# A change to a kernel

A Trainium2 kernel in raw Bass. Each change is traced through the code before it is run; then its result is given, and at the end why.

## The inputs

From the reference program:

~~~python
D_MODEL = 1024
BATCH = 1
SEQ = 256
DEPTH = 2
CHUNK = 64
HEAD_DIM = 64
N_Q_HEADS = 8
N_KV_HEADS = 2
ATTN_WIDTH = N_Q_HEADS * HEAD_DIM
KV_WIDTH = N_KV_HEADS * HEAD_DIM
WINDOW = 128
WINDOW_CHUNKS = WINDOW // CHUNK
ROPE_DIM = HEAD_DIM // 4
ROPE_THETA = 500000.0
CONV_WIDTH = D_MODEL // 2
CONV_KERNEL = 31
SSM_WIDTH = D_MODEL // 2
SSM_GROUP = 16
SSM_GROUPS = SSM_WIDTH // SSM_GROUP
SSM_STATE = 64
N_BRANCH = 3
D_FF = -(-8 * D_MODEL // (3 * 256)) * 256
EPS = 1e-6
DT_MIN = 1e-3
DT_MAX = 1e-1
NEG_INF = -1e30
OFF_K = ATTN_WIDTH
OFF_V = OFF_K + KV_WIDTH
OFF_CA = OFF_V + KV_WIDTH
OFF_CB = OFF_CA + CONV_WIDTH
OFF_SU = OFF_CB + CONV_WIDTH
OFF_G = OFF_SU + SSM_WIDTH
IN_WIDTH = OFF_G + N_BRANCH * D_MODEL
kernel_name = "hybrid_swa_conformer_s5_adaln_trunk"
~~~

The reference program's inputs, by name, type and shape:

~~~text
x: float32 [1, 256, 1024]
c: float32 [1, 1024]
positions: int32 [1, 256]
w_mod: float32 [2, 1024, 6144]
b_mod: float32 [2, 6144]
norm1_g: float32 [2, 1024]
w_in: float32 [2, 1024, 5376]
attn_sinks: float32 [2, 8]
w_attn_o: float32 [2, 512, 1024]
conv_dw_w: float32 [2, 31, 512]
conv_dw_b: float32 [2, 512]
conv_ln_g: float32 [2, 512]
conv_ln_b: float32 [2, 512]
conv_pw_w: float32 [2, 512, 1024]
ssm_a_re: float32 [2, 32, 64]
ssm_a_im: float32 [2, 32, 64]
ssm_log_dt: float32 [2, 32]
ssm_b_re: float32 [2, 32, 64, 16]
ssm_b_im: float32 [2, 32, 64, 16]
ssm_c_re: float32 [2, 32, 16, 64]
ssm_c_im: float32 [2, 32, 16, 64]
ssm_d: float32 [2, 512]
ssm_glu_a: float32 [2, 512, 1024]
ssm_glu_b: float32 [2, 512, 1024]
w_out: float32 [2, 1024, 1024]
norm2_g: float32 [2, 1024]
w_ffn_in: float32 [2, 1024, 5632]
w_ffn_out: float32 [2, 2816, 1024]
final_norm_g: float32 [1024]
~~~

## The kernel

This version passes the check below. Parts that the changes do not touch are left out, as marked.

~~~python
from contextlib import ExitStack
import numpy as np
import concourse.bass as bass
from concourse import mybir
ALU = mybir.AluOpType
ACT = mybir.ActivationFunctionType
F32 = mybir.dt.float32
F32R = mybir.dt.float32r
I32 = mybir.dt.int32
AX_X = mybir.AxisListType.X
P = 128
D = 1024
T = 256
DEPTH = 2
DK = D // P
# ... lines 16 to 27 left out
NC = T // STEPS
DFF = 2816
# ... lines 30 to 34 left out
OFF_K, OFF_V, OFF_CA, OFF_CB, OFF_SU, OFF_G = 512, 640, 768, 1280, 1792, 2304
BC = 256
# ... lines 37 to 44 left out
M_SH1, M_SC1, M_G1, M_SH2, M_SC2, M_G2 = 0, 8, 16, 24, 32, 40
# ... lines 46 to 56 left out
NAMES = block_names()
NB = len(NAMES)
AT = {name: i for i, name in enumerate(NAMES)}
PAIRED, SINGLE = ("gs", "ga", "gc", "wo"), ("gla", "glb", "ao", "cp")
TILES = T // P
def n_units(name):
    kind, n = name
    return TILES if kind in SINGLE or kind in PAIRED and n % 2 else 1
# ... lines 65 to 68 left out
def plan_banks():
    bank_of, before, owner = {}, {}, {}
    for l in range(DEPTH):
        owner[4] = owner[5] = ("y", l)
        turn = 0
        for i, (kind, n) in enumerate(NAMES):
            if i in (WIDE.start, WIDE.stop):
                turn = 0
# ... lines 77 to 107 left out
PREP_AT = AT[("fg", 1)]
# ... lines 109 to 118 left out
N_RAW, N_HI, N_LO = 4, 3, 2
AHEAD = 2
# ... lines 121 to 129 left out
        elif i in NEXT_MOD_AT:
# ... lines 131 to 142 left out
    count, slot_of, landed, after = [0] * N_RAW, {}, {}, {}
    owner = [None] * N_RAW
    for n, item in enumerate(items):
# ... lines 146 to 150 left out
ITEMS, SLOT, LANDED, AFTER = plan_loads()
# ... lines 152 to 158 left out
class Steps:
    def __init__(self, sem):
        self.sem, self.n = sem, 0
    def __call__(self, ins):
        self.n += 1
        ins.then_inc(self.sem, 1)
        return self.n
def trunk(nc, A, out):
    with ExitStack() as ctx:
        def sb(name, shape, dt=F32):
            return ctx.enter_context(nc.sbuf_tensor(name, shape, dt))
        def sem(name):
            return ctx.enter_context(nc.semaphore(name))
        bank = [ctx.enter_context(nc.psum_tensor(f"bank{n}", [P, 512], F32)) for n in range(8)]
# ... lines 173 to 176 left out
        raw = [sb(f"raw{n}", [P, 2048]) for n in range(N_RAW)]
        whi = [sb(f"whi{n}", [P, 2048], F32R) for n in range(N_HI)]
        wlo = [sb(f"wlo{n}", [P, 2048], F32R) for n in range(N_LO)]
        x = sb("x", [P, TILES, D])
        h = sb("h", [P, DK, T])
        hhi = sb("hhi", [P, DK, T], F32R)
        hlo = sb("hlo", [P, DK, T], F32R)
        gate = sb("gate", [P, DK, T])
        gates = gate[:, :, :].rearrange("p a b -> p (a b)").rearrange("p (t n) -> p t n", t=TILES)
        bhi = sb("bhi", [P, 4, T], F32R)
        blo = sb("blo", [P, 4, T], F32R)
# ... lines 188 to 193 left out
        prod = sb("prod", [P, 4, T])
        m = gate[:, 4:8, :]
        u_ssm = sb("u_ssm", [P, CT, T])
        ys = u_ssm
        g2 = u_ssm[:, :, :].rearrange("p a b -> p (a b)")
        uc = sb("uc", [P, CT, PAD + T])
        yc = sb("yc", [P, CT, T])
        qT = h[:, 0:4, :]
        kT = sb("kT", [P, T])
        vv = sb("vv", [P, 3, P])
        rtmp = m[:, 0:2, :]
        pr = h[:, 4:6, :].rearrange("p a b -> p (a b)").rearrange("p (t k) -> p t k", t=4)
        pT = h[:, 6:8, :].rearrange("p a b -> p (a b)").rearrange("p (t k) -> p t k", t=4)
# ... lines 207 to 212 stand in the diff
        iota = sb("iota", [P, NC + 8])
        ident = sb("ident", [P, P])
        ones = sb("ones", [P, P])
        rot = sb("rot", [P, P])
# ... lines 217 to 221 left out
        crow = sb("crow", [DK, P])
        vec = [sb(f"vec{l}", [P, VROWS]) for l in range(DEPTH)]
        ldv = [sb(f"ldv{l}", [P, ST]) for l in range(DEPTH)]
        tapv = [sb(f"tapv{l}", [P, CT, TAPS]) for l in range(DEPTH)]
        sink = sb("sink", [P, DEPTH, NQ])
        modv = sb("modv", [P, 48])
        scale1 = sb("scale1", [P, DK])
        scale2 = sb("scale2", [P, DK])
        cact = sb("cact", [P, DK])
        cact32 = sb("cact32", [P, DK, 32])
# ... lines 232 to 244 left out
        mix = blx[:, 0:2048].rearrange("p (t n) -> p t n", t=TILES)
# ... lines 246 to 248 left out
        ss = sb("ss", [P, 2 * TILES])
        rb = sb("rb", [P, TILES])
        rt = sb("rt", [P, TILES])
# ... lines 252 to 258 left out
        s_c, s_const, s_const2, s_x = sem("c_landed"), sem("const_landed"), sem("late_const_landed"), sem("x_landed")
        s_bc = [sem(f"bc_landed{l}") for l in range(DEPTH)]
        s_rows = [sem(f"rows_landed{l}") for l in range(DEPTH)]
        s_land = [sem(f"raw_landed{n}") for n in range(N_RAW)]
        s_hi, s_unit, s_modused = sem("hi_ready"), sem("unit_ready"), sem("mod_weights_used")
        s_lo = {"pool": sem("lo_ready_pool"), "dve": sem("lo_ready_dve")}
        s_dve, s_act = sem("dve_step"), sem("act_step")
        s_out = sem("out_stored")
        ldt_spread, vec_tr, vec_cp, c_tr, silu_c, c_ready = (
# ... lines 268 to 275 stand in the diff
            sem(n) for n in "u_ready z_ready z_used s_ready y_ready y_used ys_hi ys_lo".split())
        qk_ready, rot_ready, rope_ready, vt_ready, v_ready = (
            sem(n) for n in "qk_ready rot_ready rope_ready vt_ready v_ready".split())
        sc_ready, mx_ready, ex_ready, pr_ready, pt_ready, pt_copied, pv_ready, at_copied, at_hi, at_lo = (
            sem(n) for n in "sc_ready mx_ready ex_ready pr_ready pt_ready pt_copied pv_ready at_copied at_hi at_lo".split())
        sigb_ready, uc_ready, conv_ready, csum_ready, mean_ready, cent_ready, csq_ready, cvar_ready, cstd_ready, cnorm_ready, csilu_ready, c_hi, c_lo = (
            sem(n) for n in "sigb_ready uc_ready conv_ready csum_ready mean_ready cent_ready csq_ready cvar_ready cstd_ready cnorm_ready csilu_ready c_hi c_lo".split())
        gate_ready, ao_read, cp_read, glsig_ready, gl_read, gl_mixed = (
            sem(n) for n in "gate_ready ao_read cp_read glsig_ready gl_read gl_mixed".split())
        x_mid, x_next, silu_ready, act_ready, act_hi, act_lo, ffn_sum = (
            sem(n) for n in "x_mid x_next silu_ready act_ready act_hi act_lo ffn_sum".split())
        prep_exp, prep_ang, prep_sin, bc_src, bc_tr, bc_cp, ca_ready, kt_ready, kf_zero, kf_ready = (
            sem(n) for n in "prep_exp prep_ang prep_sin bc_src bc_tr bc_cp ca_ready kt_ready kf_zero kf_ready".split())
        pos_copied, rope_ang, rope_sin, tab_ang, tab_sin, tab_ready = (
            sem(n) for n in "pos_copied rope_ang rope_sin tab_ang tab_sin tab_ready".split())
        fin_ready, fin_act, fin_dve = (
            sem(n) for n in "fin_ready fin_act fin_dve".split())
        w_in, w_ffn_in = A["w_in"], A["w_ffn_in"]
        def by_k(w, l):
# ... lines 295 to 300 stand in the diff
        def small_vectors(eng, l):
            for r0, n, name in ((R_N1, 8, "norm1_g"), (R_N2, 8, "norm2_g"), (R_DWB, 4, "conv_dw_b"),
                                (R_LNG, 4, "conv_ln_g"), (R_LNB, 4, "conv_ln_b"), (R_D, 4, "ssm_d")):
                eng.dma_start(rows[r0:r0 + n, :], A[name][l].rearrange("(r c) -> r c", c=P)).then_inc(s_rows[l], 16)
# ... lines 305 to 313 left out
        def load_x(eng):
            for j in range(2):
                eng.dma_start(x[:, j, :], A["x"][0, j * P:(j + 1) * P, :]).then_inc(s_x, 16)
# ... lines 317 to 319 left out
        def late_constants(eng):
            eng.dma_start(ones[:, :], A["c_ones"]).then_inc(s_const2, 16)
            eng.dma_start(rot[:, :], A["c_rot"]).then_inc(s_const2, 16)
            eng.dma_start(iota[:, :], A["c_iota"]).then_inc(s_const2, 16)
            eng.dma_start(posi, A["positions"].to_broadcast([P, T])).then_inc(s_const2, 16)
            eng.dma_start(sink[:, :, :], A["attn_sinks"].rearrange("(o l) q -> o l q", o=1).to_broadcast([P, DEPTH, NQ])).then_inc(s_const2, 16)
        @block.sync
        def _(sp):
            sp.dma_start(crow[:, :], A["c"].rearrange("b (r c) -> (b r) c", c=P)).then_inc(s_c, 16)
            sp.dma_start(ident[:, :], A["c_ident"]).then_inc(s_const, 16)
            sp.dma_start(consts[:, :], A["c_small"]).then_inc(s_const, 16)
            def main(l, i, dst):
# ... lines 332 to 334 left out
                if kind in ("su", "ca", "cb", "kv"):
                    c0 = {"su": OFF_SU, "ca": OFF_CA, "cb": OFF_CB, "kv": OFF_K}[kind] + BC * n
                    return [(k8, by_k(w_in, l)[:, :, c0:c0 + BC])]
                if kind in PAIRED:
                    w, c0 = (A["w_out"], 0) if kind == "wo" else (w_in, OFF_G + {"ga": 0, "gc": D, "gs": 2 * D}[kind])
                    u, part = divmod(n, 2)
# ... lines 341 to 350 left out
                if kind in ("fg", "fu"):
                    c0 = n * BC + (DFF if kind == "fu" else 0)
                    return [(k8, by_k(w_ffn_in, l)[:, :, c0:c0 + BC])]
                return [(dst.rearrange("p (k n) -> p k n", k=2), by_k(A["w_ffn_out"], l)[:, 2 * n:2 * n + 2, :])]
            for item in ITEMS:
                if item == ITEMS[1]:
                    load_x(sp)
                was = AFTER.get(item)
                if was and was[0] == "main":
                    e = lo_engine(was[2])
                    sp.wait_ge(s_lo[e], LO_NO[(was[1], was[2])] + 1)
                elif was:
                    sp.wait_ge(s_modused, MOD_NO[was] + 1)
                dst, landed, _ = landed_in(item)
                if item[0] == "mod":
                    _, l, ng, k = item
                    if k == 4 and (l, ng) != (0, 0):
                        sp.wait_ge(mod_tr, 3 * l + ng)
                        if ng != 1:
                            sp.wait_ge(g_tr, 4 * l + (2 if ng == 2 else 0))
# ... lines 371 to 377 stand in the diff
                        sp.dma_start(d, src).then_inc(landed, 16)
                    if item[1] == 0 and DEPTH > 1 and item[2] == AT[("fg", 0)]:
                        sp.wait_ge(c_lo, 1)
                        b_and_c(sp, 1)
                    if item[1:] == (DEPTH - 1, AT[("fg", 0)]):
                        sp.wait_ge(s_ready, 2 * DEPTH)
                        sp.dma_start(final_g, A["final_norm_g"].rearrange("(o n) -> o n", o=1).to_broadcast([P, D])).then_inc(s_final_g, 16)
            for n in range(4):
                j, c = divmod(n, 2)
# ... lines 387 to 390 left out
        def _(pe):
            mm = nc.tensor.matmul
            def hi_lo(o, w_hi, w_lo, a_hi, a_lo, start, stop):
                mm(o, w_hi, a_hi, start=start, stop=False, skip_group_check=True)
                mm(o, w_hi, a_lo, start=False, stop=False, skip_group_check=True)
                return mm(o, w_lo, a_hi, start=False, stop=stop, skip_group_check=True)
            def unit_bank(l, i, n=0):
# ... lines 398 to 414 left out
                return bank[BANK_OF[(l, i, n)]]
            def mod_block(l, ng, k):
                item = ("mod", l, ng, k)
                weights, landed, value = landed_in(item)
                pe.wait_ge(landed, value)
                if MOD_NO[item] == 0:
                    pe.wait_ge(c_ready, 1)
                elif k == 0:
                    pe.wait_ge(mod_ready, MOD_NO[item] // DK)
                for q in range(4):
                    last = mm(b_mod[32 * q:32 * q + 32, :], cact32[:, k, :], weights[:, q * 512:(q + 1) * 512],
                              start=(k == 0), stop=(k == DK - 1), skip_group_check=True)
                last.then_inc(s_modused, 1)
            def mod_columns(n):
                pe.wait_ge(mod_row, n + 1)
                for j in range(4):
                    last = mm(b_mod[:, 4 * j:4 * j + 4], modrow[:, j * P:(j + 1) * P], consts[:, 0:4], start=(j == 0), stop=(j == 3), skip_group_check=True)
                last.then_inc(mod_tr, 1)
            def g_rows(l, ng, half):
                pe.wait_ge(mod_row, 3 * l + ng + 1)
                if ng == 1 and half == 0:
                    pe.wait_ge(v_ready, l + 1)
                else:
# ... lines 438 to 454 stand in the diff
                    pe.wait_ge(hlo_ready, H_PER_LAYER * l + H0["wo"] + g - 1)
                n, t = divmod(g, TILES)
                for k in range(4):
                    last = nc.tensor.transpose((b_s, b_t)[g % 2][:, k * P:(k + 1) * P], mix[:, t, (4 * n + k) * P:(4 * n + k + 1) * P], ident[:, :])
                last.then_inc(mixt_ready, 1)
            def ssm_in(l):
                pe.wait_ge(u_ready, 2 * l + 2)
                pe.wait_ge(bc_cp, ROUNDS * (l + 1))
                if l == 0:
                    pe.wait_ge(kf_ready, 1)
                for k in range(CT):
                    for a in range(2):
                        for j in range(STEPS):
                            for q in range(4):
                                r = slice(32 * q, 32 * q + 32)
                                o = b_z[q][:, (2 * k + a) * NC:(2 * k + a + 1) * NC]
                                last = mm(o, bl[r, a, STEPS - 1 - j, k, :], u_ssm[r, k, j * NC:(j + 1) * NC],
                                          start=(k == 0 and a == 0 and j == 0), stop=(j == STEPS - 1), skip_group_check=True)
                last.then_inc(z_ready, 1)
            def ssm_within(l):
                pe.wait_ge(kf_ready, l + 1)
# ... lines 476 to 480 left out
            def ssm_out(l, half):
                pe.wait_ge(s_ready, 2 * l + half + 1)
                s = state[half].rearrange("p a (q c n) -> p a q c n", q=2, c=CT)
                for k in range(CT):
                    for j in range(STEPS):
                        c0 = (k % 2) * T + j * NC
# ... lines 487 to 586 left out
            def main_block(l, i, middle):
                kind, n = NAMES[i]
                mi = l * NB + i
                W, V = whi[mi % N_HI], wlo[mi % N_LO]
                pe.wait_ge(s_lo[lo_engine(i)], LO_NO[(l, i)] + 1)
                w8 = [w[:, :].rearrange("p (k n) -> p k n", k=DK) for w in (W, V)]
                w4 = [w[:, :].rearrange("p (k n) -> p k n", k=4) for w in (W, V)]
                if n == 0 and kind in ("su", "fg"):
                    o = unit_bank(l, i)
                    for k in range(DK):
                        done = H_PER_LAYER * l + H0[kind] + k + 1
                        pe.wait_ge(hlo_ready, done)
# ... lines 599 to 613 left out
                elif kind in PAIRED:
                    part = n % 2
                    for t in range(TILES):
                        o = bank[BANK_OF[(l, i - 1, t)]] if part else unit_bank(l, i, t)
                        tok = slice(t * P, (t + 1) * P)
                        if kind == "wo" and n < 2:
                            pe.wait_ge(hlo_ready, H_PER_LAYER * l + H0["wo"] + 2 * part + t + 1)
# ... lines 621 to 629 left out
                elif kind == "fo":
                    w2 = [w[:, :].rearrange("p (k n) -> p k n", k=2) for w in (W, V)]
                    pe.wait_ge(act_lo, l * NF + n + 1)
                    for t in range(TILES):
                        tok = slice(t * P, (t + 1) * P)
                        for half in range(2):
                            cols = slice(half * 512, (half + 1) * 512)
                            for k in range(2):
                                a = (n % 2) * 2 + k
                                last = hi_lo(bank[4 + 2 * t + half][:, :], bhi[:, a, tok], blo[:, a, tok], w2[0][:, k, cols], w2[1][:, k, cols],
                                             n == 0 and k == 0, n == NF - 1 and k == 1)
                            if n == NF - 1 and (t, half) != (TILES - 1, 1):
# ... lines 642 to 645 left out
                else:
                    o = unit_bank(l, i)
                    for c in range(2):
                        for k in range(DK):
                            st = [w[:, k, c * P:(c + 1) * P] for w in w8]
                            last = hi_lo(o[:, c * T:(c + 1) * T], st[0], st[1], hhi[:, k, :], hlo[:, k, :], k == 0, k == DK - 1)
                        if c == 0:
                            middle()
                    last.then_inc(s_unit, 1)
            def small_columns(l):
                pe.wait_ge(s_rows[l], 16 * N_ROWS)
# ... lines 657 to 662 stand in the diff
                    last = nc.tensor.transpose(b_y[:, 256 + c * 32:256 + c * 32 + TAPS], taps[:, c * P:(c + 1) * P], ident[0:TAPS, 0:TAPS])
                last.then_inc(vec_tr, 1)
            def side(l, t):
                if t == ROPE_Q_AT:
# ... lines 667 to 688 left out
                if l + 1 < DEPTH and t in ROUND_AT[l + 1]:
                    for n in ROUND_AT[l + 1][t]:
                        prep_round(l + 1, n)
                if l + 1 < DEPTH and t == TAPS_AT[l + 1]:
# ... lines 693 to 698 left out
                    conv_stat(l, int(t == CONV_VAR_AT))
            pe.wait_ge(s_const, 32)
            pe.wait_ge(s_c, 16)
            nc.tensor.transpose(b_mod[:, 0:DK], crow[:, :], ident[0:DK, 0:DK]).then_inc(c_tr, 1)
# ... lines 703 to 720 stand in the diff
                        mod_columns(n)
                    if NAMES[i] in (("su", 0), ("fg", 0)):
                        behind_norm(l, i)
                    else:
                        for m3 in mods_at(l, i):
                            mod_block(*m3)
# ... lines 727 to 732 stand in the diff
            late_constants(pool)
            pool.wait_ge(s_modused, 5)
            b_and_c(pool, 0)
            nc.gpsimd.memset(kf[:, :, :, :], 0.0).then_inc(kf_zero, 1)
            for l in range(DEPTH):
                for i in range(NB):
                    if lo_engine(i) != "pool":
                        continue
                    mi = l * NB + i
                    pool.wait_ge(s_hi, mi + 1)
                    if mi >= N_LO:
                        pool.wait_ge(s_unit, used(mi - N_LO))
                    nc.gpsimd.tensor_tensor(wlo[mi % N_LO][:, :], raw[SLOT[("main", l, i)]][:, :], whi[mi % N_HI][:, :].bitcast(F32),
                                            ALU.subtract).then_inc(s_lo["pool"], 1)
        @block.scalar
        def _(act):
# ... lines 749 to 752 left out
            def hi(mi):
                if mi >= DEPTH * NB:
                    return
                item = ("main", *divmod(mi, NB))
                act.wait_ge(s_land[SLOT[item]], LANDED[item])
                if mi >= N_HI:
                    act.wait_ge(s_unit, used(mi - N_HI))
                fn(whi[mi % N_HI][:, :], raw[SLOT[item]][:, :], ACT.Copy).then_inc(s_hi, 1)
            def unit(l, i, n=0):
                act.wait_ge(s_unit, l * UNITS + UNIT0[i] + n + 1)
                return bank[BANK_OF[(l, i, n)]][:, :]
            def square(n, t, half):
                if n == 0:
                    act.wait_ge(s_x, 32)
                elif n % 2:
                    act.wait_ge(x_mid, 4 * (n // 2) + 2 * half + t + 1)
                else:
                    act.wait_ge(x_next, 4 * (n // 2 - 1) + 2 * t + half + 1)
                c = 2 * t + half
                fn(h[:, 2 * c:2 * c + 2, :], x[:, t, half * 512:(half + 1) * 512].rearrange("p (a b) -> p a b", a=2), ACT.Square,
                   accum_out=ss[:, c:c + 1]).then_inc(sq_ready, 1)
            def root(n, t):
                act.wait_ge(rb_ready, TILES * n + t + 1)
# ... lines 776 to 784 stand in the diff
                fn(hhi[:, 4 * n:4 * n + 4, t * P:(t + 1) * P], (b_s, b_t)[g % 2][:, :].rearrange("p (k q) -> p k q", k=4), ACT.Copy).then_inc(hhi_ready, 1)
            def g_copy(l, ng, half):
                act.wait_ge(g_tr, 4 * l + 2 * (ng - 1) + half + 1)
                dst = g1 if ng == 1 else g2
                act.wait_ge(s_ready, 2 * l + 2)
                act.wait_ge(ys_lo, l + 1)
                fn(dst[:, half * 512:(half + 1) * 512], b_y[:, :], ACT.Copy).then_inc(g_ready, 1)
# ... lines 792 to 798 left out
            def round_copy(l, n):
                act.wait_ge(bc_tr, ROUNDS * l + n + 1)
                src = round_bank(l, n)[:, :]
                if n < B_ROUNDS:
                    a, t = divmod(n, STEPS)
                    fn(bl[:, a, t], src.rearrange("p (c n) -> p c n", c=CT), ACT.Copy).then_inc(bc_cp, 1)
                else:
                    a = n - B_ROUNDS
                    fn(ct[:, a], src.rearrange("p (s o) -> p s o", s=ST), ACT.Copy, scale=(1.0, -1.0)[a]).then_inc(bc_cp, 1)
            def taps_copy(l):
# ... lines 809 to 813 left out
                last.then_inc(kf_ready, 1)
            def table(l):
# ... lines 816 to 822 left out
                fn(cos, cos, ACT.Identity, scale=-2.0, bias=ones[:, 0:1]).then_inc(tab_ready, 1)
# ... lines 824 to 831 left out
            def probs_copy(l, r):
                act.wait_ge(pt_ready, 4 * l + r + 1)
                fn(pT[:, :, :], b_t[:, :].rearrange("p (t q) -> p t q", t=4), ACT.Copy).then_inc(pt_copied, 1)
            def att_copy(l, r):
# ... lines 836 to 838 left out
                fn(att[p, :, j * P:(j + 1) * P], b_t[p, :].rearrange("p (t q) -> p t q", t=4), ACT.Copy).then_inc(at_copied, 1)
            def att_hi(l):
                act.wait_ge(at_copied, 4 * (l + 1))
                act.wait_ge(s_unit, used(l * NB + AT[("gla", 1)]))
                fn(bhi[:, :, :], att, ACT.Copy).then_inc(at_hi, 1)
            def conv_mean(l):
                act.wait_ge(csum_ready, l + 1)
                fn(mean[:, :], b_t[:, 0:T], ACT.Copy, scale=1.0 / CW).then_inc(mean_ready, 1)
                act.wait_ge(cent_ready, l + 1)
                fn(uc[:, :, 0:T], yc[:, :, :], ACT.Square).then_inc(csq_ready, 1)
            def conv_silu(l):
                act.wait_ge(cvar_ready, l + 1)
                fn(mean[:, :], b_t[:, T:2 * T], ACT.Sqrt, bias=consts[:, 7:8], scale=1.0 / CW).then_inc(cstd_ready, 1)
# ... lines 852 to 856 left out
                act.wait_ge(s_unit, used(l * NB + AT[("ao", 1)]))
                fn(bhi[:, :, :], yc[:, :, :], ACT.Copy).then_inc(c_hi, 1)
            def ssm_hi(l):
                act.wait_ge(y_used, l + 1)
                fn(bhi[:, :, :].rearrange("p k (n j) -> p k n j", j=STEPS), ys[:, :, :].rearrange("p k (j n) -> p k n j", j=STEPS),
                   ACT.Copy).then_inc(ys_hi, 1)
            def post(l, i):
                kind, n = NAMES[i]
                two = slice(2 * n, 2 * n + 2)
                if kind == "su":
                    fn(u_ssm[:, two, :].rearrange("p k (j n) -> p k n j", j=STEPS), unit(l, i).rearrange("p (k n j) -> p k n j", k=2, j=STEPS),
                       ACT.Copy).then_inc(u_ready, 1)
                elif kind == "q":
                    fn(qT[:, two, :], halves(unit(l, i)), ACT.Copy).then_inc(qk_ready, 1)
                elif kind == "kv":
                    b = unit(l, i)
                    fn(kT[:, :], b[:, 0:T], ACT.Copy)
                    fn(vT[:, :], b[:, T:2 * T], ACT.Copy).then_inc(qk_ready, 1)
# ... lines 875 to 878 left out
                elif kind in ("ga", "gc", "gs"):
# ... lines 880 to 882 left out
                    for t in range(TILES):
# ... lines 884 to 889 left out
                        fn(gates[:, t, u * 512:(u + 1) * 512], bank[BANK_OF[(l, i - 1, t)]][:, :], ACT.Sigmoid).then_inc(gate_ready, 1)
                elif kind == "glb":
                    for t in range(TILES):
# ... lines 893 to 896 left out
                elif kind == "fg":
# ... lines 898 to 900 left out
                    a = 2 * (n % 2)
                    fn(gate[:, a:a + 2, :], halves(b), ACT.Silu).then_inc(silu_ready, 1)
                elif kind == "wo":
# ... lines 904 to 909 stand in the diff
                        act.wait_ge(s_unit, used(l * NB + AT[("fo", n - 2)]))
                    a = 2 * (n % 2)
                    fn(bhi[:, a:a + 2, :], gate[:, a:a + 2, :], ACT.Copy).then_inc(act_hi, 1)
            def side(l, t):
# ... lines 914 to 938 left out
                if l + 1 < DEPTH and t in ROUND_AT[l + 1]:
                    for n in ROUND_AT[l + 1][t]:
                        round_copy(l + 1, n)
                if l + 1 < DEPTH and t == TABLE_AT[l + 1]:
                    table(l + 1)
                if l + 1 < DEPTH and t == TAPS_AT[l + 1]:
# ... lines 945 to 949 left out
            fn(cact[:, :], b_mod[:, 0:DK], ACT.Silu).then_inc(silu_c, 1)
            for t in range(TILES):
                for half in range(2):
# ... lines 953 to 958 stand in the diff
            hi(1)
            norm_hi(0, 4, DK)
            for l in range(DEPTH):
                for i in range(NB):
# ... lines 963 to 975 stand in the diff
                            prep(l + 1)
                    if (l, i) == (0, 2):
                        act.wait_ge(rope_ang, 1)
                        fn(sinr[:, :], tmp[:, 0, :], ACT.Sin)
# ... lines 980 to 992 stand in the diff
                fn(gates[:, t, 0:512], gates[:, t, 0:512], ACT.Copy, scale=rt[:, t:t + 1]).then_inc(fin_act, 1)
        @block.vector
        def _(dve):
# ... lines 996 to 1001 left out
            def rows4(ap, n):
                return ap.rearrange("p (o t) -> p o t", o=1).to_broadcast([P, n, T])
            def halves(ap):
# ... lines 1005 to 1018 stand in the diff
            def reduce_angle(dst, src, k):
                then(V.tensor_scalar(k, src, 1.0 / TWO_PI, ROUND, ALU.mult, ALU.add))
                then(V.tensor_scalar(k, k, ROUND, None, ALU.subtract))
                then(V.scalar_tensor_tensor(out=dst, in0=k, scalar=-C1, in1=src, op0=ALU.mult, op1=ALU.add))
                then(V.scalar_tensor_tensor(out=dst, in0=k, scalar=-C2, in1=dst, op0=ALU.mult, op1=ALU.add))
                then(V.scalar_tensor_tensor(out=dst, in0=k, scalar=-C3, in1=dst, op0=ALU.mult, op1=ALU.add))
                return V.tensor_scalar(dst, dst, PI_LOW, -PI_LOW, ALU.min, ALU.max)
            EARLY = ("ao", "cp", "gla", "wo")
            dt, th, dr, turn, ang, turns, nre, d1, d2, fre, fim, t1, t2 = (small[:, n, :] for n in range(13))
# ... lines 1028 to 1033 left out
            def discretize(l):
# ... lines 1035 to 1039 left out
                then(reduce_angle(ang, th, turn))
# ... lines 1041 to 1045 left out
                tt(pw[:, 1], pw[:, 1], pw[:, 5], ALU.subtract).then_inc(prep_ang, 1)
# ... lines 1047 to 1119 left out
            def table(l):
# ... lines 1121 to 1125 left out
                tt(a, a, k, ALU.subtract).then_inc(tab_ang, 1)
# ... lines 1127 to 1130 left out
            def mod_vectors(l, ng):
                n = 3 * l + ng
                dve.wait_ge(mod_tr, n + 1)
                c0 = 16 * ng
                V.tensor_copy(modv[:, c0:c0 + 16].rearrange("p (q j) -> p j q", q=4), b_mod[:, 0:16].rearrange("p (j q) -> p j q", q=4)).then_inc(mod_ready, 1)
                dve.wait_ge(mod_ready, n + 1)
                if ng != 1:
                    s, m0, r0 = (scale1, M_SC1, R_N1) if ng == 0 else (scale2, M_SC2, R_N2)
                    V.scalar_tensor_tensor(out=s[:, :], in0=modv[:, m0:m0 + DK], scalar=1.0, in1=vec[l][:, r0:r0 + DK], op0=ALU.add,
                                           op1=ALU.mult).then_inc(scale_ready, 1)
                    dve.wait_ge(scale_ready, 2 * l + (ng == 2) + 1)
            def mod_bias(n):
                dve.wait_ge(s_bias, 16 * (n + 1))
                dve.wait_ge(s_modused, DK * (n + 1))
                tt(modrow[:, :], b_mod[:, :], modrow[:, :], ALU.add).then_inc(mod_row, 1)
            def part_sum(n, t):
                dve.wait_ge(sq_ready, 4 * n + (t if n % 2 else 2 * t) + 1)
                V.tensor_scalar(rb[:, t:t + 1], ss[:, 2 * t:2 * t + 1], 1.0 / D, EPS, ALU.mult, ALU.add).then_inc(rb_ready, 1)
            def root(n, t):
                dve.wait_ge(rms_ready, TILES * n + t + 1)
                last = V.reciprocal(rt[:, t:t + 1], rt[:, t:t + 1])
                if n < 2 * DEPTH:
                    then(last)
                    last = V.tensor_scalar(rinv[:, t * P:(t + 1) * P], ident[:, :], rt[:, t:t + 1], None, ALU.mult)
# ... lines 1155 to 1169 stand in the diff
                tok = slice(t * P, (t + 1) * P)
                tt(hlo[:, 4 * n:4 * n + 4, tok], (b_s, b_t)[g % 2][:, :].rearrange("p (k q) -> p k q", k=4),
                   hhi[:, 4 * n:4 * n + 4, tok].bitcast(F32), ALU.subtract).then_inc(hlo_ready, 1)
            def rope(l, c):
# ... lines 1174 to 1176 left out
                q = qT[:, 2 * c:2 * c + 2, :] if c < 2 else kT[:, :].rearrange("p (o t) -> p o t", o=1)
                step(V.tensor_tensor(rtmp[:, 0:w, :], src, rows4(sinr[:, :], w), ALU.mult))
                then(V.tensor_tensor(q, q, rows4(cosr[:, :], w), ALU.mult))
                V.tensor_tensor(q, q, rtmp[:, 0:w, :], ALU.add).then_inc(rope_ready, 1)
# ... lines 1181 to 1184 left out
            def softmax_max(l, r):
                n = 4 * l + r
                j, g = divmod(r, 2)
# ... lines 1188 to 1201 left out
            def att_lo(l):
                dve.wait_ge(at_hi, l + 1)
                V.tensor_tensor(blo[:, :, :], att, bhi[:, :, :].bitcast(F32), ALU.subtract).then_inc(at_lo, 1)
            def ssm(l, half):
# ... lines 1206 to 1235 left out
                tt(s[:, 1], s2[:, 0], c2[:, 1], ALU.add).then_inc(s_ready, 1)
# ... lines 1237 to 1255 left out
            def conv_center(l):
                dve.wait_ge(mean_ready, l + 1)
                V.tensor_tensor(yc[:, :, :], yc[:, :, :], rows4(mean[:, :], 4), ALU.subtract).then_inc(cent_ready, 1)
            def conv_norm(l):
# ... lines 1260 to 1263 left out
                V.tensor_tensor(blo[:, :, :], yc[:, :, :], bhi[:, :, :].bitcast(F32), ALU.subtract).then_inc(c_lo, 1)
            def ssm_lo(l):
                dve.wait_ge(ys_hi, l + 1)
                in_time = "p k (n j) -> p k n j"
                tt(blo[:, :, :].rearrange(in_time, j=STEPS), ys[:, :, :].rearrange("p k (j n) -> p k n j", j=STEPS),
                   bhi[:, :, :].bitcast(F32).rearrange(in_time, j=STEPS), ALU.subtract).then_inc(ys_lo, 1)
            def post(l, i, parts=(0, 1)):
                kind, n = NAMES[i]
                if kind == "ca":
                    b = unit(l, i)
                    dve.wait_ge(sigb_ready, 2 * l + n + 1)
                    V.tensor_tensor(uc[:, 2 * n:2 * n + 2, PAD:PAD + T], halves(b), tmp[:, :, :], ALU.mult).then_inc(uc_ready, 1)
                    dve.wait_ge(uc_ready, 2 * l + n + 1)
                elif kind in ("ao", "cp", "gla"):
                    for t in parts:
# ... lines 1279 to 1293 left out
                        else:
                            tt(flat(tmp), b, gates[:, t, cols], ALU.mult).then_inc(cp_read, 1)
                            dve.wait_ge(cp_read, v)
                            tt(mix[:, t, cols], mix[:, t, cols], flat(tmp), ALU.add).then_inc(mixed, 1)
                            dve.wait_ge(mixed, v)
                elif kind == "wo":
# ... lines 1300 to 1303 left out
                    for t in parts:
                        v = 4 * l + 2 * u + t + 1
                        dve.wait_ge(s_unit, l * UNITS + UNIT0[i] + t + 1)
                        if t == 0 and u == 0:
                            dve.wait_ge(g_ready, 4 * l + 2)
                        tt(flat(tmp), bank[BANK_OF[(l, i - 1, t)]][:, :], g1[:, cols], ALU.mult).then_inc(wo_read, 1)
                        dve.wait_ge(wo_read, v)
                        tt(x[:, t, cols], x[:, t, cols], flat(tmp), ALU.add).then_inc(x_mid, 1)
                        dve.wait_ge(x_mid, v)
                        if u == 0:
                            part_sum(2 * l + 1, t)
                elif kind == "fu":
# ... lines 1316 to 1321 left out
                    V.tensor_tensor(blo[:, a, :], gate[:, a, :], bhi[:, a, :].bitcast(F32), ALU.subtract).then_inc(act_lo, 1)
                elif kind == "fo" and n == NF - 1:
                    dve.wait_ge(g_ready, 4 * l + 4)
                    for t in range(TILES):
                        for half in range(2):
                            c = 2 * t + half
                            v = 4 * l + c + 1
                            cols = slice(half * 512, (half + 1) * 512)
                            if c < 3:
                                dve.wait_ge(ffn_sum, 3 * l + c + 1)
                            else:
                                dve.wait_ge(s_unit, used(l * NB + i))
                            tt(flat(tmp), bank[4 + c][:, :], g2[:, cols], ALU.mult).then_inc(fo_read, 1)
                            dve.wait_ge(fo_read, v)
                            tt(x[:, t, cols], x[:, t, cols], flat(tmp), ALU.add).then_inc(x_next, 1)
                            dve.wait_ge(x_next, v)
                            if half == 0:
                                part_sum(2 * l + 2, t)
                            if l == DEPTH - 1:
# ... lines 1341 to 1350 stand in the diff
                V.tensor_copy(tapv[l][:, :, :], b_y[:, 256:384].rearrange("p (c k) -> p c k", c=CT)[:, :, 0:TAPS]).then_inc(vec_cp, 1)
            def side(l, t):
                if t == ROPE_Q_AT:
# ... lines 1354 to 1381 left out
                if l + 1 < DEPTH and t == TABLE_AT[l + 1]:
                    table(l + 1)
                for a in range(2):
                    if l + 1 < DEPTH and t == POWERS_AT[l + 1][a]:
                        c_powers(l + 1, a)
                if l + 1 < DEPTH and t == DECAY_AT[l + 1]:
# ... lines 1388 to 1397 left out
            V.tensor_copy(cact32[:, :, :], bcast(cact[:, :], 32)).then_inc(c_ready, 1)
            for t in range(TILES):
                part_sum(0, t)
# ... lines 1401 to 1406 stand in the diff
            discretize(0)
            b_factor(0)
            lo(0)
            mod_bias(0)
            mod_vectors(0, 0)
            norm(0, "su", 0, scale1, M_SH1)
            lo(1)
            b_source(0, 0)
            for l in range(DEPTH):
                for i in range(NB):
                    for n in mod_ends_at(l, i - 2):
                        mod_vectors(*divmod(n, 3))
# ... lines 1419 to 1421 left out
                    if NAMES[i][0] in EARLY:
                        post(l, i, (0,))
                    side(l, 2 * i + 1)
                    if (l, i) == (0, 2):
# ... lines 1426 to 1430 left out
                        then(V.tensor_scalar(cosr[:, :], cosr[:, :], -2.0, 1.0, ALU.mult, ALU.add))
                    if l + 1 < DEPTH:
                        if i == PREP_AT - 1:
                            small_vectors_in(l + 1)
                        if i == PREP_AT:
                            discretize(l + 1)
                        if i == PREP_AT + 1:
                            b_factor(l + 1)
                        if i in B_AT[l + 1]:
# ... lines 1440 to 1459 stand in the diff
                V.tensor_scalar(gates[:, t, 512:1024], gates[:, t, 512:1024], rt[:, t:t + 1], None, ALU.mult).then_inc(fin_dve, 1)
_INS = ("x", "c", "positions", "w_mod", "b_mod", "norm1_g", "w_in", "attn_sinks", "w_attn_o", "conv_dw_w", "conv_dw_b",
        "conv_ln_g", "conv_ln_b", "conv_pw_w", "ssm_a_re", "ssm_a_im", "ssm_log_dt", "ssm_b_re", "ssm_b_im", "ssm_c_re",
# ... lines 1463 to 1469 left out
    half = ROPE_DIM // 2
# ... lines 1471 to 1483 left out
def kernel(**inputs):
# ... lines 1485 to 1488 left out
    A = {n: nc.dram_tensor(f"in_{n}", a.shape, mybir.dt.from_np(a.dtype), kind="ExternalInput").ap() for n, a in arrays.items()}
# ... lines 1490 to 1493 left out
~~~

## The check

Each version is built for the chip and then run in the instruction-level simulator with its race detector on. The run must end, and the outputs must be finite and agree with the reference within bounds. A version can fail by a data race, a semaphore race, a deadlock, NaN or inf, wrong values, a read of memory that it has not written, or a refusal by the build. The simulator fills memory that was never written with NaN and refuses most reads of bytes that still belong to an earlier tile.

## Change 1, to the kernel above

~~~diff
--- before.py
+++ after.py
@@ -207,6 +207,7 @@
         tmp = sb("tmp", [P, 2, T])
         rinv = sb("rinv", [P, T])
         vT = mean = rinv
+        rinv_rows = kT
         modrow = sb("modrow", [P, 512])
         cosr = sb("cosr", [P, T])
         sinr = sb("sinr", [P, T])
@@ -268,8 +269,8 @@
             sem(n) for n in "ldt_spread vec_tr vec_cp c_tr silu_c c_ready".split())
         row_zero, s_bias, mod_row, mod_tr, mod_ready, scale_ready, g_tr, g_ready = (
             sem(n) for n in "row_zero bias_landed mod_row mod_tr mod_ready scale_ready g_tr g_ready".split())
-        sq_ready, rb_ready, rms_ready, diag_ready, xt_ready, h_full, hhi_ready, hlo_ready = (
-            sem(n) for n in "sq_ready rb_ready rms_ready diag_ready xt_ready h_full hhi_ready hlo_ready".split())
+        sq_ready, rb_ready, rms_ready, diag_ready, xt_ready, rinv_spread, rinv_copied, h_full, hhi_ready, hlo_ready = (
+            sem(n) for n in "sq_ready rb_ready rms_ready diag_ready xt_ready rinv_spread rinv_copied h_full hhi_ready hlo_ready".split())
         mixed, mixt_ready, wo_read, fo_read, s_final_g = (
             sem(n) for n in "mixed mixt_ready wo_read fo_read final_g_landed".split())
         u_ready, z_ready, z_used, s_ready, y_ready, y_used, ys_hi, ys_lo = (
@@ -295,6 +296,11 @@
             return w[l].rearrange("(k p) n -> p k n", p=P)
         def landed_in(item):
             return raw[SLOT[item]][:, :], s_land[SLOT[item]], LANDED[item]
+        def turned_x(n, k):
+            b = (1, 3, 4, 5) if n and n % 2 == 0 else (4, 5, 6, 7)
+            return bank[b[k // 2]][:, (k % 2) * T:(k % 2 + 1) * T]
+        def rinv_bank(n):
+            return bank[1 if n == 0 else 3 if n % 2 else 6]
         def round_bank(l, n):
             return b_y if l else (b_s, b_t)[n % 2]
         block = ctx.enter_context(nc.Block())
@@ -371,7 +377,7 @@
                         load_bias(sp, l, ng)
                     sp.dma_start(dst, A["w_mod"][l, k * P:(k + 1) * P, ng * MODC:(ng + 1) * MODC]).then_inc(landed, 16)
                 else:
-                    if item[1:] == (0, PREP_AT) and DEPTH > 1:
+                    if item[1:] == (0, AT[("gc", 3)]) and DEPTH > 1:
                         sp.wait_ge(gl_read, 4)
                         small_vectors(sp, 1)
                     for d, src in main(item[1], item[2], dst):
@@ -438,17 +444,24 @@
                     pe.wait_ge(g_ready, 4 * l + 2 * (ng - 1) + half)
                 r = 32 * (2 * (ng - 1) + half)
                 mm(b_y[:, :], ones[r:r + 1, :], modrow[r:r + 1, :], start=True, stop=True, skip_group_check=True).then_inc(g_tr, 1)
-            def turn(n):
-                for t in range(TILES):
-                    pe.wait_ge(diag_ready, TILES * n + t + 1)
-                    if t == 0 and n and n % 2 == 0:
-                        pe.wait_ge(fo_read, 2 * n)
-                    for k in range(DK):
-                        c0 = (k % 2) * T + t * P
-                        last = mm(bank[4 + k // 2][:, c0:c0 + P], x[:, t, k * P:(k + 1) * P], rinv[:, t * P:(t + 1) * P],
-                                  start=True, stop=True, skip_group_check=True)
-                        if t == TILES - 1:
-                            last.then_inc(xt_ready, 1)
+            def turn_part(n, t, half):
+                if n == 0:
+                    pe.wait_ge(s_x, 32)
+                elif n % 2:
+                    pe.wait_ge(x_mid, 4 * (n // 2) + 2 * half + t + 1)
+                else:
+                    pe.wait_ge(x_next, 4 * (n // 2 - 1) + 2 * t + half + 1)
+                    if t == 0 and half == 0:
+                        pe.wait_ge(kf_ready, n // 2 + 1)
+                for k in range(4 * half, 4 * half + 4):
+                    last = nc.tensor.transpose(turned_x(n, k)[:, t * P:(t + 1) * P], x[:, t, k * P:(k + 1) * P], ident[:, :])
+                last.then_inc(xt_ready, 1)
+            def spread_rinv(n, t):
+                pe.wait_ge(diag_ready, TILES * n + t + 1)
+                if n % 2:
+                    pe.wait_ge(g_ready, 4 * (n // 2) + 4)
+                mm(rinv_bank(n)[:, t * P:(t + 1) * P], ones[:, :], rinv[:, t * P:(t + 1) * P], start=True, stop=True,
+                   skip_group_check=True).then_inc(rinv_spread, 1)
             def mix_turn(l, g):
                 pe.wait_ge(mixed, 4 * l + g + 1)
                 if g >= 2:
@@ -657,6 +670,7 @@
                 pe.wait_ge(ldt_spread, l + 1)
                 if l:
                     pe.wait_ge(g_ready, 4 * l)
+                    pe.wait_ge(rinv_copied, TILES * 2 * l)
                 nc.tensor.transpose(b_y[:, 0:VROWS], rows, ident[0:VROWS, 0:VROWS])
                 nc.tensor.transpose(b_y[:, P:P + ST], ldtr, ident[0:ST, 0:ST])
                 for c in range(CT):
@@ -703,18 +717,34 @@
             for k in range(DK):
                 mod_block(0, 0, k)
                 if k == 4:
-                    turn(0)
+                    pe.wait_ge(s_const2, 16 * 5)
+                    for t in range(TILES):
+                        for half in range(2):
+                            turn_part(0, t, half)
+                    for t in range(TILES):
+                        spread_rinv(0, t)
                 if k == 5:
                     small_columns(0)
-            pe.wait_ge(s_const2, 16 * 5)
             mod_columns(0)
             def behind_norm(l, i):
                 n = 2 * l + (NAMES[i][0] == "fg")
                 mods = mods_at(l, i)
-                if n:
+                if n % 2:
+                    turn_part(n, 0, 1)
                     for m3 in mods:
                         mod_block(*m3)
-                    turn(n)
+                    spread_rinv(n, 0)
+                    turn_part(n, 1, 1)
+                    spread_rinv(n, 1)
+                elif n:
+                    turn_part(n, 0, 0)
+                    turn_part(n, 0, 1)
+                    for m3 in mods:
+                        mod_block(*m3)
+                    turn_part(n, 1, 0)
+                    spread_rinv(n, 0)
+                    turn_part(n, 1, 1)
+                    spread_rinv(n, 1)
             for l in range(DEPTH):
                 for i in range(NB):
                     for n in mod_ends_at(l, i - 2):
@@ -727,6 +757,9 @@
                     side(l, 2 * i)
                     if i == PREP_AT - 1 and l + 1 < DEPTH:
                         small_columns(l + 1)
+                    if NAMES[i] == ("wo", 3):
+                        for t in range(TILES):
+                            turn_part(2 * l + 1, t, 0)
                     main_block(l, i, lambda: side(l, 2 * i + 1))
         @block.gpsimd
         def _(pool):
@@ -776,9 +809,14 @@
                 act.wait_ge(sq_ready, 4 * n + 3 + t if n % 2 else 4 * n + 2 * t + 2)
                 fn(rt[:, t:t + 1], ss[:, 2 * t + 1:2 * t + 2], ACT.Sqrt, bias=rb[:, t:t + 1], scale=1.0 / D).then_inc(rms_ready, 1)
             def norm_hi(n, k0, k1):
+                shift = M_SH2 if n % 2 else M_SH1
                 for k in range(k0, k1):
                     act.wait_ge(h_full, DK * n + k + 1)
-                    fn(hhi[:, k, :], h[:, k, :], ACT.Copy).then_inc(hhi_ready, 1)
+                    fn(hhi[:, k, :], h[:, k, :], ACT.Identity, bias=modv[:, shift + k:shift + k + 1]).then_inc(hhi_ready, 1)
+            def rinv_copy(n):
+                for t in range(TILES):
+                    act.wait_ge(rinv_spread, TILES * n + t + 1)
+                    fn(rinv_rows[:, t * P:(t + 1) * P], rinv_bank(n)[:, t * P:(t + 1) * P], ACT.Copy).then_inc(rinv_copied, 1)
             def mix_hi(l, g):
                 n, t = divmod(g, TILES)
                 act.wait_ge(mixt_ready, 4 * l + g + 1)
@@ -904,6 +942,8 @@
                     if n % 2:
                         for t in range(TILES):
                             square(2 * l + 1, t, n // 2)
+                            if n == 3:
+                                root(2 * l + 1, t)
                 elif kind == "fu":
                     act.wait_ge(act_ready, l * NF + n + 1)
                     if n >= 2:
@@ -953,6 +993,7 @@
                     square(0, t, half)
             for t in range(TILES):
                 root(0, t)
+            rinv_copy(0)
             prep(0)
             hi(0)
             norm_hi(0, 0, 4)
@@ -963,13 +1004,12 @@
                     side(l, 2 * i)
                     if i in BEFORE_NORM:
                         fn(unused[:, :], consts[:, 7:8], ACT.Sqrt)
+                    hi(l * NB + i + AHEAD)
                     if i == NB - 1:
                         for t in range(TILES):
                             for half in range(2):
                                 square(2 * l + 2, t, half)
                             root(2 * l + 2, t)
-                    else:
-                        hi(l * NB + i + AHEAD)
                     side(l, 2 * i + 1)
                     if l + 1 < DEPTH:
                         if i == PREP_AT:
@@ -980,13 +1020,11 @@
                         fn(cosr[:, :], tmp[:, 0, :], ACT.Sin, scale=0.5).then_inc(rope_sin, 1)
                     post(l, i)
                     if NAMES[i] == ("wo", 3):
-                        for t in range(TILES):
-                            root(2 * l + 1, t)
+                        rinv_copy(2 * l + 1)
                         norm_hi(2 * l + 1, 0, DK)
                 if l + 1 < DEPTH:
-                    norm_hi(2 * l + 2, 0, DK // 2)
-                    hi((l + 1) * NB + AHEAD - 1)
-                    norm_hi(2 * l + 2, DK // 2, DK)
+                    rinv_copy(2 * l + 2)
+                    norm_hi(2 * l + 2, 0, DK)
             for t in range(TILES):
                 act.wait_ge(diag_ready, TILES * 2 * DEPTH + t + 1)
                 act.wait_ge(fin_ready, 2 * t + 1)
@@ -1005,14 +1043,17 @@
                 return ap.rearrange("p (c t) -> p c t", c=2)
             def flat(ap):
                 return ap[:, :, :].rearrange("p a b -> p (a b)")
-            def lo(mi):
+            def lo(mi, half=None):
                 if mi >= DEPTH * NB or lo_engine(mi % NB) != "dve":
                     return
                 dve.wait_ge(s_hi, mi + 1)
                 if mi >= N_LO:
                     dve.wait_ge(s_unit, used(mi - N_LO))
-                V.tensor_tensor(wlo[mi % N_LO][:, :], raw[SLOT[("main", *divmod(mi, NB))]][:, :], whi[mi % N_HI][:, :].bitcast(F32),
-                                ALU.subtract).then_inc(s_lo["dve"], 1)
+                n = slice(0, 2048) if half is None else slice(1024 * half, 1024 * half + 1024)
+                part = V.tensor_tensor(wlo[mi % N_LO][:, n], raw[SLOT[("main", *divmod(mi, NB))]][:, n], whi[mi % N_HI][:, n].bitcast(F32),
+                                       ALU.subtract)
+                if half != 0:
+                    part.then_inc(s_lo["dve"], 1)
             def unit(l, i, n=0):
                 dve.wait_ge(s_unit, l * UNITS + UNIT0[i] + n + 1)
                 return bank[BANK_OF[(l, i, n)]][:, :]
@@ -1155,15 +1196,17 @@
                 last.then_inc(diag_ready, 1)
             def norm(l, kind, n, s, shift):
                 h0 = H_PER_LAYER * l + H0[kind]
+                dve.wait_ge(xt_ready, 4 * n + 4)
+                dve.wait_ge(rinv_copied, TILES * (n + 1))
                 for k in range(DK + 2):
                     if k < DK:
-                        dve.wait_ge(xt_ready, DK * n + (k | 1) + 1)
-                        V.tensor_scalar(h[:, k, :], bank[4 + k // 2][:, (k % 2) * T:(k % 2 + 1) * T], s[:, k:k + 1], modv[:, shift + k:shift + k + 1],
-                                        ALU.mult, ALU.add).then_inc(h_full, 1)
+                        V.scalar_tensor_tensor(out=h[:, k, :], in0=turned_x(n, k), scalar=s[:, k:k + 1], in1=rinv_rows[:, :],
+                                               op0=ALU.mult, op1=ALU.mult).then_inc(h_full, 1)
                     if k >= 2:
                         j = k - 2
                         dve.wait_ge(hhi_ready, h0 + j + 1)
-                        tt(hlo[:, j, :], h[:, j, :], hhi[:, j, :].bitcast(F32), ALU.subtract).then_inc(hlo_ready, 1)
+                        V.scalar_tensor_tensor(out=hlo[:, j, :], in0=h[:, j, :], scalar=modv[:, shift + j:shift + j + 1],
+                                               in1=hhi[:, j, :].bitcast(F32), op0=ALU.add, op1=ALU.subtract).then_inc(hlo_ready, 1)
             def mix_lo(l, g):
                 n, t = divmod(g, TILES)
                 dve.wait_ge(hhi_ready, H_PER_LAYER * l + H0["wo"] + g + 1)
@@ -1341,10 +1384,14 @@
                                 if c == 0:
                                     dve.wait_ge(s_final_g, 16)
                                 tt(gates[:, t, cols], x[:, t, cols], final_g[:, cols], ALU.mult).then_inc(fin_ready, 1)
+                        if t == TILES - 1:
+                            lo(l * NB + i + AHEAD, 0)
                         root(2 * l + 2, t)
-            def small_vectors_in(l):
+                    lo(l * NB + i + AHEAD, 1)
+            def spread_ldt(l):
                 dve.wait_ge(s_rows[l], 16 * N_ROWS)
                 V.tensor_copy(ldtr.rearrange("s (g n) -> s g n", g=2), bcast(ldt[:, :], HEAD)).then_inc(ldt_spread, 1)
+            def small_vectors_in(l):
                 dve.wait_ge(vec_tr, l + 1)
                 V.tensor_copy(vec[l][:, :], b_y[:, 0:VROWS])
                 V.tensor_copy(ldv[l][:, :], b_y[:, P:P + ST])
@@ -1401,6 +1448,7 @@
             dve.wait_ge(s_const, 32)
             for t in range(TILES):
                 root(0, t)
+            spread_ldt(0)
             small_vectors_in(0)
             dve.wait_ge(s_const2, 16 * 5)
             then(V.tensor_copy(tmp[:, 1, :], posi))
@@ -1440,20 +1488,24 @@
                             b_source(l + 1, B_AT[l + 1][i][0])
                         if i == C_AT[l + 1]:
                             c_source(l + 1)
-                    if i < NB - 1:
+                    if l + 1 < DEPTH and NAMES[i] == ("wo", 2):
+                        spread_ldt(l + 1)
+                    if i < NB - 1 and NAMES[i] != ("wo", 3):
                         lo(l * NB + i + AHEAD)
                     if (l, i) == (0, 0):
                         b_source(0, 1)
                     if (l, i) == (0, 1):
                         c_source(0)
+                    if NAMES[i] == ("wo", 3):
+                        root(2 * l + 1, 0)
                     post(l, i, (1,) if NAMES[i][0] in EARLY else (0, 1))
                     if NAMES[i] == ("wo", 3):
-                        for t in range(TILES):
-                            root(2 * l + 1, t)
+                        lo(l * NB + i + AHEAD, 0)
+                        root(2 * l + 1, 1)
+                        lo(l * NB + i + AHEAD, 1)
                         norm(l, "fg", 2 * l + 1, scale2, M_SH2)
                 if l + 1 < DEPTH:
                     norm(l + 1, "su", 2 * l + 2, scale1, M_SH1)
-                    lo((l + 1) * NB + 1)
             for t in range(TILES):
                 dve.wait_ge(diag_ready, TILES * 2 * DEPTH + t + 1)
                 dve.wait_ge(fin_ready, 2 * t + 2)
~~~

### Trace

1. Hunks in order.
 - `rinv_rows = kT`: new alias of a [128,256] buffer.
 - New semaphores `rinv_spread`, `rinv_copied`.
 - `turned_x`: banks 4,5,6,7 for n=0 and odd n, banks 1,3,4,5 for n=2. `rinv_bank`: 1, 3, 6.
 - SP: layer-1 `small_vectors` moves from `PREP_AT` to `("gc",3)`.
 - PE: `turn` becomes `turn_part` (plain transposes) and `spread_rinv`; `small_columns` gains a `rinv_copied` wait.
 - PE prologue and `behind_norm` are reordered; half 0 of the odd turn goes before `wo 3`.
 - ACT: `norm_hi` adds the shift; `rinv_copy` is new; `root` moves into `post`; `hi` at `NB-1` moves ahead of the squares.
 - DVE: `lo` in halves, new `norm`, `spread_ldt` split off, `root` moved.

2. Arithmetic. Before, PE formed x.T times diag(rinv), then DVE did `s*v + shift`. Now the transpose gives x.T, `ones.T @ diag(rinv)` puts rinv[token] on every partition, and DVE computes `(turned_x * s) * rinv_rows`. The shift comes as `bias=modv[:, shift+k]` in `hhi` and again in `(h + shift) - hhi`. The Trainium skill's ScalarE page gives `func(scale*in + bias)`, so hi plus lo still represents h+shift. `h` no longer holds the shift; the printed consumers of the normalised data use `hhi` and `hlo`. The values agree.

3. Operand legality. `scalar_tensor_tensor` in `norm` has one PSUM tensor (`turned_x`) and one SBUF tensor (`rinv_rows`). The PSUM page allows at most one PSUM tensor input. Its hlo form reads only SBUF, all from partition 0. Transposes write 128 fp32 columns within a bank. Legal.

4. Counts of `xt_ready`. Each `turn_part` increments once, so four per n, and `norm` waits `4*n+4`: 4, 8, 12, 16. `rinv_copied` rises two per n; `norm` waits 2, 4, 6, 8. `small_columns(1)` waits `TILES*2*1` = 4, reached after n=1. All match.

5. Prologue. At k==4 PE waits `s_const2` 80. Does the pool queue first need a later PE increment? `late_constants(pool)` stands before `pool.wait_ge(s_modused, 5)`, and `mod_block(0,0,4)` has already been issued. `spread_rinv(0,t)` needs `diag_ready` 1, 2 from DVE `root(0,t)`, which needs ACT `root(0,t)`; both precede `small_vectors_in(0)` and `rinv_copy(0)`. `spread_ldt(0)` comes before the `vec_tr` wait, so `small_columns(0)` at k==5 gets `ldt_spread` 1. Closed.

6. Ownership of kT. n=0: ACT copies rinv, DVE reads it in `norm`, and the `kv` post writes kT after its unit, which follows all eight hlo values. n=1: ACT rewrites kT after `rinv_spread` 3; the attention output has by then passed through `ao` and `wo`, so score reads are done. n=2: `diag_ready` for n=2 comes from DVE after `norm` n=1. Every writer is behind the last reader.

7. `modv` read by ACT. Its writer waits `mod_ready` on DVE before `norm`, and `h_full` comes later. Could the next layer overwrite a shift while ACT reads it? DVE waits each `hhi_ready` inside `norm`, so the reads are complete before DVE proceeds. Closed.

8. Banks at n=2. Last `fo` outputs are `bank[4+c]`. `turn_part(2,0,0)` writes banks 1 and 3 after x_next 1 and `kf_ready` 2. `turn_part(2,0,1)` writes 4 and 5 after x_next 2, so c=0 and c=1 are read. `spread_rinv(2,0)` writes bank 6 after `turn_part(2,1,0)` waited x_next 3, so c=2 is read. Unit banks of the last `fg/fu` were read before `act_lo`, which `fo 10` awaits. Whether `su 0` lands in bank 1 or 3 depends on omitted `plan_banks` lines. For bank 1, the first `hlo_ready` follows DVE reads of k=0,1 anyway, since DVE issues k=0..2 first and is strict FIFO.

9. Banks at odd n. Half 0 writes 4 and 5 before `main_block` of `wo 3`, with accumulators of `wo 2` open. It waits x_mid 1 and 2 (l=0), which cover `wo 1` only. If `wo 2` sat in bank 4 or 5, the transpose would overwrite its partial sum. Lines 77 to 107, which assign the banks, are left out; no printed line puts `wo 2` there. Half 1 writes 6 and 7 after x_mid 3 and 4; their `mix_turn` data has been consumed through `hlo_ready`. Bank 3 is used after `g_ready` 4l+4, matching the last `b_y` copy.

10. Does half 0 before `wo 3` starve anything? x_mid 2 needs `wo 1` posted by DVE, which needs `g_ready` 2 and `s_unit`; DVE iteration `wo 1` takes `lo(wo 3)` on `s_hi` and `used(wo 1)`. No printed wait needs `wo 3`. The positions of `g_rows` calls are in omitted `side` lines. The same holds for the `g_ready` 4l+4 wait before `spread_rinv(odd)`: `small_columns(1)` already required it, though one block later and after `side(l, 2*i)`.

11. Odd-norm cycle. DVE `root(1,0)` waits rms 3. ACT `post(wo 3)` does `square(1,0,1)` needing x_mid 3, supplied by the early `post(l,i,(0,))`. Then `root(1,0)` waits `sq_ready` 4+3 = 7, reached by that square; t=1 waits 8. The rb values came from `part_sum` at u=0. Then `lo(fu 0)` is done after the post; ACT `hi(fu 0)` precedes its post, and `used(wo 3)` is needed, which PE has issued. No cycle.

12. Layer end. ACT now does `hi((l+1)*NB+1)` before the squares, and DVE stops at `part_sum(2,0)` until square 0. PE reaches the mods of `su 0` only after x_next 2. If the load of block (1,1) waited for one of those mods, ACT, DVE and PE would form a ring. Slot assignment is in omitted lines 121 to 150. With four raw buffers reused in turn, the ring would need three or more such mods ahead of (1,1). Nothing printed shows it. The unit wait `used(NB-2)` closes.

13. `lo` halves. Half 0 has no increment; half 1 covers disjoint columns and increments `s_lo` once. VectorE is strict FIFO by the Trainium skill's PSUM page, and `fn(kT)` before `fn(vT).then_inc` uses the same form on ACT. At mi = 2*NB `lo` returns. `LO_NO` stays right, one increment each.

14. `small_vectors` at `gc 3` keeps its `gl_read` 4 wait. `gl_read` 4 comes from `gla 1`, and `gc 3` lies behind `gla 1`, so the wait resolves. `spread_ldt(1)` at `wo 2` waits `s_rows[1]`; its target `ldtr` is placed on an omitted line. Its consumer waits `ldt_spread` 2.

15. Weighing. Counts, arithmetic, buffer aliases and the x reads all close. The riskiest access is the early transpose into banks 4 and 5 before `wo 3`; x_mid orders it against `wo 1`, and the bank of `wo 2` is unseen. Second is the earlier `hi` at the layer end. Neither is a shown fault, so the forecast is a pass, with residual risk of wrong values or a deadlock.

Verdict before the run: it passes the check (chance of passing: 69 in 100).

### Result

The version failed with a data race.

~~~text
PsumBankConflict: PSUM bank conflict (core 0): Activation READ(bank1) and the earlier PE WRITE(bank1) both use PSUM bank 1, partitions 0-31, and nothing orders them: the earlier instruction is PE instruction #39 and engine Activation is only synchronized with PE instructions through #38.
Prior Instruction I-524 :  PE Matmult wait:S[diag_ready]>=2 out=[dt.float32@bank1_set+128:[[512, 128], [1, 128]]] in=[dt.float32@rinv_set+128:[[256, 128], [1, 128]], dt.float32@ones_set:[[128, 128], [1, 128]]] start_tensor_calc=True stop_tensor_calc=True tile_size=(128, 128) tile_position=(0, 0)  update:S[rinv_spread]++1
Current Instruction I-6941 : ACT Activation wait:S[rinv_spread]>=1 out=[dt.float32@kT_set:[[256, 128], [1, 128]]] in=[dt.float32@bank1_set:[[512, 128], [1, 128]], 0, 1, 0] func=ActivationFunctionType.Copy  update:S[rinv_copied]++1
~~~

## Trying a fix

The PE line waits for `diag_ready` 2 and writes `bank1` from column 128: `spread_rinv(0, 1)`, PE instruction #39. The Activation line waits for `rinv_spread` 1 and reads `bank1` from column 0 into `kT`: the t=0 pass of `rinv_copy(0)`, ordered only behind #38. `rinv_bank(n)` holds both tiles in one bank, so disjoint columns still conflict, as the Trainium skill's PSUM page states. The change's wait `TILES * n + t + 1` set this off. For every n, each copy must follow both spreads, so its count must be `TILES * (n + 1)`. The one shared line also mends banks 3 and 6. `norm` already waits for all four `xt_ready` increments, so its reads lack this slip. Widening the wait keeps the banks and PE order unchanged.

~~~diff
--- before.py
+++ after.py
@@ -816,5 +816,5 @@
             def rinv_copy(n):
                 for t in range(TILES):
-                    act.wait_ge(rinv_spread, TILES * n + t + 1)
+                    act.wait_ge(rinv_spread, TILES * (n + 1))
                     fn(rinv_rows[:, t * P:(t + 1) * P], rinv_bank(n)[:, t * P:(t + 1) * P], ACT.Copy).then_inc(rinv_copied, 1)
             def mix_hi(l, g):
~~~

The copies now wait for counts 2, 4, 6 and 8, each the second spread of its n. ACT issues both `root` calls before `rinv_copy`, and neither spread waits for `rinv_copied`, so the wider wait closes no ring. `rinv_copied` still rises twice per n. The remaining risk is a hidden second fault: the early transposes into banks 4 and 5, or the earlier `hi` at the layer end, both resting on left-out lines. A pass is likelier than not. Chance of passing: 79 in 100.

The patched version passed the check.

The run confirms that ordering the t=0 copy behind both spreads removes the reported bank 1 conflict, and no other fault appeared; the patched version was not run on a chip. Banks 3 and 6 passed under the same line but were not tested apart. The patch cures the fault and gives up the overlap that was the fault. "each copy must follow both spreads" is too strong: an order the other way, with the second spread behind the first copy, or separate free banks for the two t, would also do.

## Why change 1 failed

The rule is the bank with its partitions, not the bytes: a TensorE write and a ScalarE read need an order even on disjoint columns. Before the change, `turn` incremented `xt_ready` only at `t == TILES - 1` and `norm` waited for `DK * n + (k | 1) + 1`, so DVE read a bank only once both token tiles of both its chunks were in it.

A chip is exposed too. When such a pair accesses one bank and quadrant at the same time, the PSUM page cited above has it raise `PSUM_COLLISION` (status 1004), and colliding reads mostly return wrong data.

The trace in hindsight. No step set ACT's `rinv_copy` against PE's second `spread_rinv`. Step 4 checked that `rinv_copied` adds up, and step 5 ended "Closed." after following only progress: who increments what, not who touches bank 1 meanwhile. Step 6 even used "after `rinv_spread` 3" but looked only at kT, the destination. Step 15's claim that counts and aliases "all close" therefore left out the bank.

The suspicions of step 9 (transposes before `wo 3`) and step 12 (earlier `hi`) concern lines that the patched version keeps, and the check found no fault there.

To carry over. When two engines use one PSUM bank, check that every access by the one is ordered before or after every access by the other in that bank and quadrant, whichever columns they touch.
